# A change to a kernel

A Trainium2 kernel in Tile. Each change is traced through the code before it is run; then its result is given, and at the end why.

## The inputs

From the reference program:

~~~python
D_MODEL = 2048
BATCH = 1
SEQ = 256
DEPTH = 1
DEC_BATCH = 8
DEC_SEQ = 1
PAST_LEN = 2048
PAGE_SIZE = 128
N_META = 16
H_RET = 8
DK_RET = D_MODEL // H_RET
DV_RET = D_MODEL // H_RET
DK_HG = 128
H_HG = D_MODEL // DK_HG
DV_HG = D_MODEL // H_HG
D_FF = ((8 * D_MODEL // 3 + 127) // 128) * 128
CHUNK_RET = 128
CHUNK_HG = 64
N_PROJ = 10
ALPHA = (2 * DEPTH) ** 0.25
BETA = (8 * DEPTH) ** -0.25
LN_EPS = 1e-5
ROPE_BASE = 10000.0
kernel_name = "hybrid_retention_hgrn2_macaron_step"
_drawn_inputs = setup_inputs
def setup_inputs(seed: int = 0) -> dict:
    key = jax.random.key(seed)
    ks = jax.random.split(key, 21)
    f32 = jnp.float32
    sD = D_MODEL ** -0.5
    sF = D_FF ** -0.5
    def nrm(k, shape, scale):
        return jax.random.normal(k, shape, f32) * scale
    return {
        "x_prompt": nrm(ks[0], (BATCH, SEQ, D_MODEL), 1.0),
        "x_sample": nrm(ks[1], (DEC_BATCH, DEC_SEQ, D_MODEL), 1.0),
        "state_ret": nrm(ks[2], (DEPTH, DEC_BATCH, H_RET, DK_RET, DV_RET), 0.5),
        "state_hgrn": nrm(ks[3], (DEPTH, DEC_BATCH, H_HG, DK_HG, DV_HG), 0.5),
        "meta_tokens": nrm(ks[4], (N_META, D_MODEL), 1.0),
        "ln1_g": 1.0 + nrm(ks[5], (DEPTH, D_MODEL), 0.02),
        "ln1_b": nrm(ks[6], (DEPTH, D_MODEL), 0.02),
        "ffn1_w_gate": nrm(ks[7], (DEPTH, D_MODEL, D_FF), sD),
        "ffn1_w_up": nrm(ks[8], (DEPTH, D_MODEL, D_FF), sD),
        "ffn1_w_down": nrm(ks[9], (DEPTH, D_FF, D_MODEL), sF * BETA),
        "w_in": nrm(ks[10], (DEPTH, D_MODEL, N_PROJ * D_MODEL), sD),
        "hgrn_lb_logits": nrm(ks[11], (DEPTH + 1, D_MODEL), 0.1),
        "hgrn_norm_g": 1.0 + nrm(ks[12], (DEPTH, D_MODEL), 0.02),
        "w_out": nrm(ks[13], (DEPTH, D_MODEL, D_MODEL), sD * BETA),
        "ln2_g": 1.0 + nrm(ks[14], (DEPTH, D_MODEL), 0.02),
        "ln2_b": nrm(ks[15], (DEPTH, D_MODEL), 0.02),
        "ffn2_w_gate": nrm(ks[16], (DEPTH, D_MODEL, D_FF), sD),
        "ffn2_w_up": nrm(ks[17], (DEPTH, D_MODEL, D_FF), sD),
        "ffn2_w_down": nrm(ks[18], (DEPTH, D_FF, D_MODEL), sF * BETA),
        "ln3_g": 1.0 + nrm(ks[19], (DEPTH, D_MODEL), 0.02),
        "ln3_b": nrm(ks[20], (DEPTH, D_MODEL), 0.02),
    }
def setup_inputs(seed=0):
    import zlib
    import numpy as np
    out = dict(_drawn_inputs(seed))
    spreads = {}
    factors = {'hgrn_norm_g': 8.0, 'ln2_g': 2.744, 'ln2_b': 2.709, 'ln3_g': 2.912, 'ln3_b': 2.871}
    for name, (base, spread) in spreads.items():
        noise = np.random.default_rng([zlib.crc32(name.encode()), seed]).standard_normal(out[name].shape)
        drawn = base * np.exp(spread * noise) if base else spread * noise
        out[name] = __import__('jax').numpy.asarray(drawn.astype(out[name].dtype))
    for name, factor in factors.items():
        out[name] = (out[name] * factor).astype(out[name].dtype)
    return out
~~~

## The kernel

This version passes the check below. Parts that the changes do not touch are left out, as marked.

~~~python
import math
from contextlib import ExitStack
import numpy as np
import concourse.bass as bass
import concourse.tile as tile
from concourse import mybir
from concourse._compat import with_exitstack
F32 = mybir.dt.float32
F32R = mybir.dt.float32r
U8 = mybir.dt.uint8
AF = mybir.ActivationFunctionType
ALU = mybir.AluOpType
PSUM = bass.MemoryType.PSUM
DRAM = bass.MemoryType.DRAM
P = 128
D = 2048
KC = D // P
DFF = 5504
FC = DFF // P
NMETA, SEQ, NS = 16, 256, 8
LP = NMETA + SEQ
T = LP + NS
TL = T - NMETA
PAST = 2048
HR, HG = 8, 16
ALPHA = 2.0 ** 0.25
EPS = 1e-5
U = 8
WP = P + 4
XP = 296
XH = XP // 2
WARM = 11
PE_CENTRED = 9
EARLY = 3
KSC = 1.0 / 16.0
LEVELS = (1, 2, 4, 8, 16, 32, 64)
MASKED = 4
MASKS = {1: [0], 2: [1, MASKED], 4: [2], 8: [3, MASKED + 1]}
W_LEVEL = 6
SCORES = ((0, 0, SEQ, P), (SEQ, P - NMETA, 2 * P - P + NMETA, P), (2 * SEQ - P + NMETA, SEQ - NMETA, NMETA, LP - 2 * P))
NSC = SCORES[2][0] + SCORES[2][2]
GAMMA = [1.0 - 2.0 ** (-5.0 - h) for h in range(HR)]
def pairs(x):
    return x.rearrange("p (b a) -> p b a", a=2)
def apart(x):
    return x.rearrange("p (b a) -> p a b", a=2)
class Halves:
    def __init__(self, tile, half, n):
        self.parts = tile.rearrange("p (a b) -> p a b", b=half)[:, :, : n // 2]
        self.all = tile.rearrange("p (a b) -> p b a", b=half)
        self.n = n
    def __getitem__(self, cols):
        c0, c1, _ = cols.indices(self.n)
        return self.all[:, c0 // 2 : c1 // 2, :]
def ffn_up_groups():
    g = []
    for m in range(0, FC, 2):
        ms = list(range(m, min(m + 2, FC)))
        g.append([("g", x) for x in ms] + [("u", x) for x in ms])
    return g
def down_groups():
    return [[m] for m in range(KC)]
def out_groups():
    return [[0, 1, 2, 3]] + [[m] for m in range(4, KC)]
QKV_ORDER = ["f", "q_h", "i_h", "q_r", "k_r", "v_r"]
LIVE = {"q_r", "q_h", "g_r", "g_h", "a_r", "a_h"}
PART = {"q_r": 0, "k_r": 1, "v_r": 2, "g_r": 3, "q_h": 4, "f": 5, "i_h": 6, "g_h": 7, "a_r": 8, "a_h": 9}
def qkv_groups(u):
    gs = [[(n, 2 * u), (n, 2 * u + 1)] for n in QKV_ORDER]
    if u == 0:
        gs = [gs[0] + gs[1], gs[2] + gs[3]] + gs[4:]
    return gs
def gate_groups(u):
    gs = []
    for c in (2 * u, 2 * u + 1):
        gs.append([("g_r", c), ("a_r", c)])
        gs.append([("g_h", c), ("a_h", c)])
    return gs
def in_groups():
    gs = qkv_groups(0)
    for u in range(1, HR):
        gs = gs + qkv_groups(u) + gate_groups(u - 1)
    return gs + gate_groups(HR - 1)
def block_order(groups, nk):
    return [(k, m) for g in groups for k in range(nk) for m in g]
@with_exitstack
def trunk(ctx: ExitStack, tc: tile.TileContext, A, O):
    nc = tc.nc
    cst = ctx.enter_context(tc.tile_pool(name="cst", bufs=1))
    xp = ctx.enter_context(tc.tile_pool(name="xp", bufs=1))
    rp = ctx.enter_context(tc.tile_pool(name="rp", bufs=1))
    wp = ctx.enter_context(tc.tile_pool(name="wp", bufs=3))
    ps_a = ctx.enter_context(tc.tile_pool(name="ps_a", bufs=4, space=PSUM))
    ps_m = ctx.enter_context(tc.tile_pool(name="ps_m", bufs=4, space=PSUM))
    drp = ctx.enter_context(tc.tile_pool(name="drp", bufs=2, space=DRAM))
    ctx.enter_context(tc.manual_schedule(engines={mybir.EngineType.PE}))
    def acc_bank(name):
        return ps_a.tile([P, 512], F32, tag="acc", name=name)
    def mx_bank(name):
        return ps_m.tile([P, 512], F32, tag="mx", name=name)
    ident = cst.tile([P, P], F32, tag="ident", name="ident")
    ones = cst.tile([P, P], F32, tag="ones", name="ones")
    ones_r = cst.tile([P, P], F32R, tag="ones_r", name="ones_r")
    eps_l = cst.tile([P, 1], F32, tag="eps_l", name="eps_l")
    eps_h = cst.tile([P, 1], F32, tag="eps_h", name="eps_h")
    lnp = cst.tile([P, 6, KC], F32, tag="lnp", name="lnp")
    lbt = cst.tile([P, 2, KC], F32, tag="lbt", name="lbt")
    ngt = cst.tile([P, KC], F32, tag="ngt", name="ngt")
    lb = cst.tile([P, KC], F32, tag="lb", name="lb")
    olb = cst.tile([P, KC], F32, tag="olb", name="olb")
    dec = cst.tile([P, 3, HR], F32, tag="dec", name="dec")
    msk = cst.tile([P, MASKED + 2, 2 * P], U8, tag="msk", name="msk")
    lnb = cst.tile([P, 2, 2, KC], F32R, tag="lnb", name="lnb")
# ... lines 114 to 117 left out
    def turn(n):
        return tc.high_priority(offset=tc.tile_snap_priority() + 100 * (40 - n))
    def stream(w_dram, turns=False):
        n_units = w_dram.shape[0]
        state = {"u": -1, "j": U, "hi": None, "lo": None}
        def load(u):
            parts = [(0, U, None)]
            if turns and u < KC // 2:
                parts = [(0, U // 2, 1), (U // 2, U, 2)] if u == 0 else [(0, U, 2 * u + 2)]
            raw = wp.tile([P, U, P], F32, tag="raw", name=f"raw{u}", bufs=3)
            hi = wp.tile([P, U, WP], F32R, tag="whi", name=f"whi{u}")[:, :, :P]
            lo = wp.tile([P, U, WP], F32R, tag="wlo", name=f"wlo{u}")[:, :, :P]
            src = w_dram[u].rearrange("p (b c) -> p b c", b=U)
            for j0, j1, n in parts:
                with tc.high_priority() if n is None else turn(n):
                    nc.sync.dma_start(raw[:, j0:j1, :], src[:, j0:j1, :])
                    for j in range(j0, j1, 2 if n == 1 else j1 - j0):
                        jn = j + 2 if n == 1 else j1
                        nc.scalar.copy(hi[:, j:jn, :], raw[:, j:jn, :])
                    nc.vector.tensor_tensor(out=lo[:, j0:j1, :], in0=raw[:, j0:j1, :], in1=hi[:, j0:j1, :].bitcast(F32), op=ALU.subtract)
            return hi, lo
        def block():
            if state["j"] == U:
                state["u"] += 1
                assert state["u"] < n_units
                state["hi"], state["lo"] = load(state["u"])
                state["j"] = 0
            j = state["j"]
            state["j"] += 1
            return state["hi"][:, j, :], state["lo"][:, j, :]
        return block
    def dense(block, nk, outs, xhi, xlo, cols=slice(0, T), hook=None, parts_in_turn=False):
        n = len(outs)
        if isinstance(cols, slice):
            cols = [cols] * n
        for k in range(nk):
# ... lines 154 to 162 left out
            if hook is not None:
                hook(k)
    def split(hi, lo, x):
        if isinstance(hi, Halves):
            hi, lo, x = hi.parts, lo.parts, apart(x)
        nc.scalar.copy(hi, x)
        nc.vector.tensor_tensor(out=lo, in0=x, in1=hi.bitcast(F32), op=ALU.subtract)
    def sums(out, hilo, part=slice(None)):
        for i, x in enumerate(hilo):
            if isinstance(x, Halves):
                o, x = pairs(out), x[:]
            elif len(x.shape) == 3 and x[:, part].shape[1] == 2:
                o, x = pairs(out), x[:, part].rearrange("p a b -> p b a")
            else:
                o, x = out, x[:, part]
            nc.tensor.matmul(o, ones_r, x, start=i == 0, stop=i == 1)
    def mul(out, a, b):
        nc.vector.tensor_tensor(out=out, in0=a, in1=b, op=ALU.mult)
    def bias(b):
        return {} if b is None else {"bias": b}
    def mul_biased(out, o, b, x):
        if b is None:
            mul(out, x, o)
        else:
            nc.vector.scalar_tensor_tensor(out=out, in0=o, scalar=b, in1=x, op0=ALU.add, op1=ALU.mult)
    def add(out, a, b):
        nc.vector.tensor_tensor(out=out, in0=a, in1=b, op=ALU.add)
    def sub(out, a, b):
        nc.vector.tensor_tensor(out=out, in0=a, in1=b, op=ALU.subtract)
    def rsqrt(tile_of, sums, scale, eps):
        v = tile_of("rv")
        r = tile_of("rr")
        t = tile_of("rt")
        nc.scalar.activation(v, sums, AF.Identity, bias=eps, scale=scale)
        nc.scalar.activation(r, v, AF.Abs_reciprocal_sqrt)
        mul(t, r, r)
        nc.vector.scalar_tensor_tensor(out=t, in0=t, scalar=-0.5, in1=v, op0=ALU.mult, op1=ALU.mult)
        nc.vector.scalar_tensor_tensor(out=r, in0=t, scalar=1.5, in1=r, op0=ALU.add, op1=ALU.mult)
        return r
    xh = [None] * KC
    xl = [None] * KC
    def x_tiles(c, which, n=T):
        for x, nm in ((xh, "xh"), (xl, "xl")):
            x[c] = Halves(xp.tile([P, XP], F32R, tag=f"{nm}{c}", name=f"{nm}{which}_{c}"), XH, n)
    def row_tile(name, n=T):
        return rp.tile([P, n], F32, tag=name, name=name)
    class Norm:
        def __init__(self, which, n, whole, lead):
            self.which, self.n, self.whole, self.lead = which, n, whole, lead
            self.g, self.b = lnp[:, 2 * which - 2, :], lnp[:, 2 * which - 1, :]
            self.d, self.dx = [None] * KC, [None] * KC
            self.c, self.waiting = None, []
            if lead:
                self.bs = lnb[:, which - 1]
                split(self.bs[:, 0, :], self.bs[:, 1, :], self.b)
        def parts(self, x, *names):
            hilo = [Halves(rp.tile([P, T], F32R, tag=name, name=name), T // 2, self.n) for name in names]
            split(*hilo, x)
            return hilo
        def row(self, name):
            return row_tile(name)[:, : self.n]
        def residual(self, m, other, op):
            n = self.n
            a = ALPHA if self.whole else 2.0 * ALPHA
            self.dx[m] = dx = row_tile(f"d{m}", T + 2)
            self.d[m] = d = dx[:, :n]
            x0, o = xh[m].n - n, pairs(d)
            nc.vector.scalar_tensor_tensor(out=o, in0=xl[m][x0:].bitcast(F32), scalar=a, in1=pairs(other), op0=ALU.mult, op1=op)
            nc.vector.scalar_tensor_tensor(out=o, in0=xh[m][x0:].bitcast(F32), scalar=a, in1=o, op0=ALU.mult, op1=ALU.add)
            if self.lead:
                nc.gpsimd.memset(dx[:, n : n + 2], 1.0)
        def chunk(self, m, f):
            if self.d[m] is not None:
                add(self.d[m], self.d[m], f)
                self.shifted(m)
                return
            self.residual(m, f, ALU.add)
            if self.c is None:
                self.waiting.append(m)
            else:
                sub(self.d[m], self.d[m], self.c)
                self.shifted(m)
        def ahead(self, m):
            if self.c is not None:
                self.residual(m, self.c, ALU.subtract)
        def shift(self):
            n = self.n
            pc = mx_bank("pc")
            nc.tensor.matmul(pc[:, :n], ones, self.d[0], start=True, stop=True)
            self.c = self.row("lnc")
            nc.scalar.mul(self.c, pc[:, :n], 1.0 / P)
            self.s1, self.s2 = self.row("ls1"), self.row("ls2")
            for m in self.waiting:
                sub(self.d[m], self.d[m], self.c)
                self.shifted(m)
# ... lines 258 to 278 left out
        def stats(self):
            n = self.n
            p1, p2 = mx_bank("p1"), mx_bank("p2")
            sums(p1[:, :n], self.parts(self.s1, "rv", "rr"))
            sums(p2[:, :n], self.parts(self.s2, "rt", "lnq"))
            self.mean = self.row("lnc")
            nc.scalar.mul(self.mean, p1[:, :n], 1.0 / D)
            var = self.row("lnq")
            mul(var, self.mean, self.mean)
            nc.vector.scalar_tensor_tensor(out=var, in0=p2[:, :n], scalar=1.0 / D, in1=var, op0=ALU.mult, op1=ALU.subtract)
            self.r = rsqrt(self.row, var, 1.0, (eps_h if self.whole else eps_l))
        def first(self, block, outs, x0s):
            n = self.n
            def hook(k):
                if k == 5:
                    self.stats()
# ... lines 295 to 302 left out
        def second(self, block, outs, x0s, into=()):
            dense(block, KC, outs, xh, xl, [slice(x0, self.n + 2) for x0 in x0s])
            self.normalise()
            return self.corrected(outs, x0s, into)
        def corrected(self, outs, x0s, into=()):
            ys = []
            for i, (o, x0) in enumerate(zip(outs, x0s)):
                w = self.n - x0
                wgb = rp.tile([P, 2], F32, tag=f"wgb{i}", name="wgb")
# ... lines 312 to 320 left out
        def normalise(self):
            for c in range(KC):
                d, b = self.d[c], self.b[:, c : c + 1]
                x_tiles(c, self.which, self.n)
                nc.scalar.activation(xh[c].parts, apart(d), AF.Identity, bias=b)
                nc.vector.scalar_tensor_tensor(
                    out=xl[c].parts, in0=apart(d), scalar=b, in1=xh[c].parts.bitcast(F32), op0=ALU.add, op1=ALU.subtract)
        def finish(self, out):
# ... lines 329 to 351 left out
            yo = ctx.enter_context(tc.tile_pool(name="yo", bufs=1))
            for c0 in range(0, KC, 2):
                y = yo.tile([P, 2, n], F32, tag=f"y{c0}", name=f"y{c0}")
# ... lines 355 to 365 left out
    def ffn(i, block, w_dn, which, before=None):
        n = T if before is None else TL
        cols = slice(0, n)
        with tc.tile_pool(name=f"h{i}", bufs=1) as hp:
            hh, hl = [None] * FC, [None] * FC
            for gn, grp in enumerate(ffn_up_groups()):
# ... lines 372 to 379 left out
                for j in range(ng):
                    m = grp[j][1]
                    sg = hp.tile([P, n], F32, tag="sg", name=f"sg{m}", bufs=2)
# ... lines 383 to 385 left out
                    hh[m] = Halves(hp.tile([P, n], F32R, tag=f"hh{m}", name=f"hh{m}"), n // 2, n)
                    hl[m] = Halves(hp.tile([P, n], F32R, tag=f"hl{m}", name=f"hl{m}"), n // 2, n)
                    split(hh[m], hl[m], sg)
            if before is not None:
                warm = hp.tile([P, 1], F32, tag="warm", name="warm")
# ... lines 391 to 399 left out
    with tc.tile_pool(name="inp", bufs=2) as ip:
        def tokens(queue, c0, c1):
            x0 = ip.tile([P, c1 - c0, T], F32, tag=f"x0{c0}", name=f"x0{c0}", bufs=1)
            queue.dma_start(x0, A["x"][:, c0:c1, :])
            for c in range(c0, c1):
                x_tiles(c, 0)
                split(xh[c], xl[c], x0[:, c - c0, :])
        pw = mx_bank("pw")
        for _ in range(WARM):
# ... lines 409 to 415 left out
        mf = ip.tile([P, MASKED + 2, 2 * P], F32, tag="mf", name="mf", bufs=1)
        nc.sync.dma_start(mf[:, :MASKED, :], A["msk"])
        for i, mi in enumerate((1, 3)):
            part = ip.tile([P, 1], F32, tag=f"part{i}", name="part", bufs=1)
# ... lines 420 to 435 left out
    with tc.tile_pool(name="yp", bufs=1) as yp:
        def parts(pool, cs):
            for n, x in (("yh", yh), ("yl", yl)):
                for c in cs:
                    x[c] = Halves(pool.tile([P, TL], F32R, tag=f"{n}{c}", name=f"{n}{c}"), TL // 2, TL)
        yh, yl, ys = [None] * KC, [None] * KC, [None] * KC
        parts(yp, range(EARLY))
        with tc.tile_pool(name="mp", bufs=1) as mp:
            rows = {n: (r if isinstance(r, list) else [r]) for n, r in {
                "cos": "d0", "sin": "d1", "gs": ["d2", "d3"], "gt": ["d4", "d5"], "y": "d6", "rot": ["d7", "d8"],
                "sro": "d9", "osh": "d10", "osr": "d11", "T2": "d12", "T4": "d13", "sqh": "ls1", "sq2": "ls2", "kth": ["d14", "d15"], "hhi": "d14", "hlo": "d15", "pr0": "d14", "pr1": "d15", "pr2": "d10", "rhi": "ls2", "rlo": "lnc",
                "sqr": "lnq", "cen": "lnc", "rv": "rv", "rr": "rr", "rt": "rt",
            }.items()}
            def tmp(name, shape=(P, T), bufs=1, dt=F32, tag=None):
                if name in rows:
                    rows[name] = rows[name][1:] + rows[name][:1]
                    return rp.tile(list(shape), dt, tag=rows[name][-1], name=name)
                return mp.tile(list(shape), dt, tag=tag or name, name=name, bufs=bufs)
            mxl = mp.tile([P, KC], F32, tag="mxl", name="mxl")
# ... lines 455 to 485 left out
            def pump(_=None):
                for th in list(threads):
                    th[1] -= 1
                    if th[1] <= 0:
                        th[1] = next(th[0], None)
                        if th[1] is None:
                            threads.remove(th)
            def start(gen, wait):
                threads.append([gen, wait])
            def project(groups):
                for grp in groups:
# ... lines 497 to 511 left out
            def evacuate(n, c0, c1, o0, o1, b0, b1):
# ... lines 513 to 549 left out
                elif n in ("g_r", "g_h"):
# ... lines 551 to 564 left out
                    else:
# ... lines 566 to 568 left out
                        ys[c0] = y if c0 < EARLY else yp.tile([P, TL], F32, tag=f"y{c0}", name=f"y{c0}")
# ... lines 570 to 573 left out
            BLOCKS = ((0, P), (P, P), (2 * P, T - 2 * P))
            def upper_lower_upper(out, x):
                n = x.shape[0]
                nc.scalar.copy(out[:n], x)
                nc.scalar.copy(out[64 : 64 + n], x)
                sub(out[32 : 32 + n], x, out[:n].bitcast(F32))
            def upper_upper_lower(out, x):
                n = x.shape[0]
                nc.scalar.copy(out[:n], x)
                nc.scalar.copy(out[32 : 32 + n], x)
                sub(out[64 : 64 + n], x, out[:n].bitcast(F32))
            def rows_out(src, width, tag):
                scr = drp.tile([NS, width], F32, tag=tag + "d", name=tag + "d")
                nc.sync.dma_start(scr, src)
                return scr
            def alone(qd, q):
                for e in range(2):
                    nc.vector.tensor_copy(qd[:, :, 128 * e + e : 128 * e + 128 : 32], q[:, :, SEQ + 4 * e : SEQ + 4 * e + 4])
            def sample_columns(on, po, os):
                nc.tensor.transpose(po[:, 3 * P :], os, ident)
                nc.vector.tensor_copy(
                    on[:, SEQ:].rearrange("p (e j) -> p e j", e=2), po[:, 3 * P :].rearrange("p (j c) -> p c j", c=32)[:, 0:2, :])
            def mix_hg(u, f, k, q, v):
# ... lines 597 to 600 left out
                Q = tmp("Q", (P, 2, SEQ))
                K = tmp("K", (P, 2, LP))
# ... lines 603 to 610 left out
                def load(h):
                    sms.append(tmp("smh", (P, NS, P), bufs=2))
                    vbs.append(tmp("vbh", (P, NS, P), bufs=2))
                    nc.sync.dma_start(vbs[h], vrow[h].partition_broadcast(P))
                    nc.sync.dma_start(sms[h], A["sg"][2 * u + h])
                hilo = [tmp("prod" + t, (P, 3, SEQ), dt=F32R, tag=t, bufs=2) for t in ("smh", "vbh")]
                for i in range(3):
                    pr = tmp(f"pr{i}", (P, SEQ))
                    if i < 2:
                        mul(pr, q[:, i, :SEQ], k[:, i, NMETA:LP])
                    else:
                        mul(pr.rearrange("p (h c) -> p h c", h=2), Q[:, :, 1::2], K[:, :, NMETA::2])
                    split(hilo[0][:, i], hilo[1][:, i], pr)
                vt = tmp("vth", (P, 2, 2, P))
                vrow = []
                for h in range(2):
                    pt = mx_bank("pt")
                    for b in range(2):
                        nc.tensor.transpose(pt[:, b * P : (b + 1) * P], v[:, h, NMETA + b * P : NMETA + (b + 1) * P], ident)
# ... lines 630 to 633 left out
                    if h:
                        nc.scalar.copy(vsm[:64], x)
                        for c in range(2):
                            vrow.append(rows_out(vsm[32 * c + 24 : 32 * c + 32, :], P, f"vh{c}"))
                            upper_lower_upper(vm[:, c, :], x[32 * c : 32 * c + NMETA])
                    yield 1
                yield 9
                pd = mx_bank("pd")
                sums(pd, hilo, slice(0, 2))
                for h in range(2):
                    nc.vector.tensor_tensor(
                        out=acc[:, 2 * P * h : 2 * P * (h + 1)].rearrange("p (b c) -> p b c", b=2),
                        in0=pd.rearrange("p (b c h) -> p h b c", b=2, h=2)[:, h],
                        in1=ident.unsqueeze(1).to_broadcast([P, 2, P]), op=ALU.mult)
                Tt = f
                for s in LEVELS:
                    if s == 4:
                        for h in range(2):
                            pl = mx_bank("pl")
                            for b in range(2):
                                nc.tensor.matmul(
                                    pl[:, 192 * b : 192 * b + 192], K[:, h, NMETA + b * P : NMETA + b * P + P],
                                    Qm.rearrange("p i (x c) -> p i x c", x=4)[:, :, 2 * h + b, :], start=True, stop=True)
                            for i, (sl, mi) in enumerate(((4, MASKS[4][0]), (8, MASKS[8][0]), (8, MASKS[8][1]))):
                                nc.vector.copy_predicated(
                                    acc[:, 2 * P * h : 2 * P * (h + 1)].rearrange("p (b n t s) -> p b n t s", b=2, t=2, s=sl)[:, :, :, 1, :],
                                    msk[:, mi, :P].rearrange("p (b n s) -> p b n s", b=2, s=sl),
                                    pl[:, :384].rearrange("p (b i n s) -> p b i n s", b=2, i=3, s=sl)[:, :, i])
                    elif s != 8:
                        pl = mx_bank("pl")
                    if s == 1:
                        sums(pl[:, :SEQ], hilo, 2)
                    elif s == 2:
                        sums(pl, hilo)
                    for h in range(2 if s > 8 else 0):
                        for b in range(2):
                            k0, q0, o = NMETA + b * P, b * P, (2 * h + b) * s
                            if s == 64:
                                j = 64 * b
                                nc.tensor.matmul(
                                    pl[j : j + s, h * s : (h + 1) * s], K[:, h, k0 : k0 + s], Q[:, h, q0 + s : q0 + 2 * s],
                                    start=True, stop=True, tile_position=(0, j))
                            else:
                                for j in range(0, P, 2 * s):
                                    nc.tensor.matmul(
                                        pl[j : j + s, o : o + s], K[:, h, k0 + j : k0 + j + s],
                                        Q[:, h, q0 + j + s : q0 + j + 2 * s], start=True, stop=True, tile_position=(0, j))
                    if s == NMETA:
                        Tt = Tt[:, :, 1:]
                    k0 = 0 if s < NMETA else NMETA
                    n = LP - k0
                    nb = n // s
                    m = nb // 2
                    t2 = Tt[:, :, :nb].rearrange("p h (n t) -> p h n t", t=2)
                    kv = K[:, :, k0:].rearrange("p h (n t s) -> p h n t s", t=2, s=s)
                    qv = Q.rearrange("p h (n t s) -> p h n t s", t=2, s=s)
                    mq = SEQ // (2 * s)
                    mul(kv[:, :, :, 0, :], kv[:, :, :, 0, :], t2[:, :, :, 1].unsqueeze(3).to_broadcast([P, 2, m, s]))
                    if s != 4:
                        mul(qv[:, :, :, 1, :], qv[:, :, :, 1, :], t2[:, :, m - mq :, 0].unsqueeze(3).to_broadcast([P, 2, mq, s]))
                    Tn = tmp(f"T{2 * s}", (P, 2, m))
                    mul(Tn, t2[:, :, :, 0], t2[:, :, :, 1])
                    Tt = Tn
                    if s == 1:
                        q4 = Q.rearrange("p h (n t i) -> p h n t i", t=2, i=2)[:, :, :, 1, :]
                        hilo = [tmp("prod" + t, (P, 2, SEQ), dt=F32R, tag=t, bufs=2) for t in ("smh", "vbh")]
                        for j in range(2):
                            pr = tmp(f"pr{j}", (P, SEQ))
                            mul(pr.rearrange("p (h n i) -> p h n i", h=2, i=2), q4,
                                K[:, :, NMETA + j :: 4].unsqueeze(3).to_broadcast([P, 2, SEQ // 4, 2]))
                            split(hilo[0][:, j], hilo[1][:, j], pr)
                    if s == 2:
                        Qm = tmp("Qm", (P, 3, 2 * P), tag="smh", bufs=2)
                        qf = Q.rearrange("p h c -> p (h c)")
                        odd = [qf.rearrange("p (n t s) -> p n t s", t=2, s=sl)[:, :, 1, :] for sl in (4, 8)]
                        nc.scalar.copy(Qm[:, 0, :].rearrange("p (n s) -> p n s", s=4), odd[0])
                        t4 = Tt[:, :, NMETA // 4 :].rearrange("p h (n t) -> p h n t", t=2)[:, :, :, 0]
                        q4 = Q.rearrange("p h (n t s) -> p h n t s", t=2, s=4)[:, :, :, 1, :]
                        mul(q4, q4, t4.unsqueeze(3).to_broadcast([P, 2, 32, 4]))
                        nc.scalar.copy(Qm[:, 1, :].rearrange("p (n s) -> p n s", s=8), odd[1])
                        t4 = Tt[:, :, NMETA // 4 :].rearrange("p h (n t) -> p h n t", t=4)[:, :, :, 1]
                        mul(Qm[:, 2, :].rearrange("p (h n s) -> p h n s", h=2, s=8),
                            Q.rearrange("p h (n t s) -> p h n t s", t=2, s=8)[:, :, :, 1, :],
                            t4.unsqueeze(3).to_broadcast([P, 2, 16, 8]))
                    if s in (4, 8):
                        pass
                    elif s == 64:
                        for b in range(2):
                            nc.scalar.copy(
                                acc[:s, :].rearrange("p (h b n s) -> p h b n s", h=2, b=2, s=s)[:, :, b, 1, :],
                                pl[b * s : (b + 1) * s, : 2 * s].rearrange("p (h s) -> p h s", h=2))
                    elif s >= 16:
                        for j in range(0, 128 // s, 2):
                            nc.scalar.copy(
                                acc[j * s : (j + 1) * s, :].rearrange("p (x n s) -> p x n s", x=4, s=s)[:, :, j + 1, :],
                                pl[j * s : (j + 1) * s, : 4 * s].rearrange("p (x s) -> p x s", x=4))
                    else:
                        x = pl.rearrange("p (c j) -> p j c", j=2) if s == 2 else pl.rearrange("p (j c) -> p j c", j=2)
                        for j, mi in enumerate(MASKS[s]):
                            nc.vector.copy_predicated(
                                acc.rearrange("p (n t s) -> p n t s", t=2, s=s)[:, :, 1, :],
                                msk[:, mi, :].rearrange("p (n s) -> p n s", s=s),
                                x[:, j].rearrange("p (n s) -> p n s", s=s))
                    if s in (16, 32):
                        load(s // 32)
                    if s != 4:
                        yield W_LEVEL + 2 * (s <= 2 or u == 1) + calm
# ... lines 741 to 761 left out
                for h in range(2):
                    S = tmp("Sh", (P, 3, P), bufs=2)
# ... lines 764 to 785 left out
                def outputs(h):
# ... lines 787 to 798 left out
                    return hilo
                def norm(h, hilo):
                    pv = mx_bank("pv")
                    sums(pv[:, :TL], hilo)
                    r = rsqrt(lambda name: tmp(name, (P, TL)), pv[:, :TL], 1.0 / P, eps_h)
                    mul(on[:, h, :], on[:, h, :], r)
# ... lines 805 to 812 left out
            def centre(x):
                np_, n = x.shape[0], x.shape[1]
                m = tmp("cen", (P, n))[:np_]
                nc.vector.tensor_reduce(out=m, in_=x, op=ALU.add, axis=mybir.AxisListType.X)
                nc.vector.tensor_scalar(out=m, in0=m, scalar1=1.0 / 256, scalar2=None, op0=ALU.mult)
                nc.vector.tensor_tensor(out=x, in0=x, in1=m.unsqueeze(2).to_broadcast([np_, n, 256]), op=ALU.subtract)
            def mix_ret(u, q, k, v):
# ... lines 820 to 823 left out
                def load(e):
                    for c in range(2):
                        sms.append(tmp("smr", (P, 4, 256), bufs=4))
                        nc.sync.dma_start(sms[2 * e + c], A["sr"][u, c, :, 4 * e : 4 * e + 4, :])
                load(0)
                NB = BLOCKS[2][1]
# ... lines 830 to 858 left out
                def scores(out, b):
                    _, l0, n, nk = SCORES[b]
                    for c in range(2):
                        nc.tensor.matmul(
                            out[:nk, :n], k[:, c, b * P : b * P + nk], q[:, c, l0 : l0 + n], start=c == 0, stop=c == 1)
                for b in range(2):
                    scores(psc[:, SCORES[b][0] :], b)
                scr = dt
                c2 = SCORES[2][0]
                mul(scr[:, :c2], psc[:, :c2], dt[:, :c2])
                scrs = [scr[:, SCORES[0][0] : SCORES[1][0]], scr[:, SCORES[1][0] : c2], sc2]
                yield 2
                for c in range(2):
                    pst = mx_bank("psr")
                    f = slice(c * P, (c + 1) * P)
                    todo = [(ks[:, i, b, f], vs[:, j, b, :].rearrange("p (c f) -> p c f", c=2)) for b in range(2) for i, j in ((0, 0), (0, 1), (1, 0))]
                    todo.append((ks2[:, c, :], vs2))
# ... lines 876 to 883 left out
                vlast = vt2.rearrange("p c f -> p (c f)")[:NB]
                centre(vlast.unsqueeze(1))
                upper_lower_upper(vs2.rearrange("p c f -> p (c f)"), vlast)
                for e in range(2):
                    vb = tmp("vbr", (P, 4, 256))
                    nc.sync.dma_start(vb, vrow[4 * e : 4 * e + 4, :].partition_broadcast(P))
                    for c in range(2):
                        sm = sms[2 * e + c]
                        nc.scalar.mul(sm, sm, GAMMA[u])
                        for j in range(4):
                            t = LP + 4 * e + j
                            nc.vector.scalar_tensor_tensor(
                                out=sm[:, j, :], in0=vb[:, j, :], scalar=k[:, c, t : t + 1], in1=sm[:, j, :],
                                op0=ALU.mult, op1=ALU.add)
                        nc.sync.dma_start(O["srs"][u, c, :, 4 * e : 4 * e + 4, :], sm)
                    yield 1 + 4 * (1 - e)
                yield 18 + 2 * calm
                pq = mx_bank("pqr")
                scores(pq[:, 256:], 2)
                for e in range(2):
# ... lines 904 to 942 left out
        with tc.tile_pool(name="yq", bufs=1) as yq:
# ... lines 944 to 956 left out
def _pack(order, block):
    n = len(order)
    assert n % U == 0
    out = np.empty((n // U, P, U, P), np.float32)
    for i, (k, m) in enumerate(order):
        out[i // U, :, i % U, :] = block(k, m)
    return out.reshape(n // U, P, U * P)
# ... lines 964 to 982 left out
    msk = np.zeros((P, MASKED, 4, 64), np.float32)
    for li, s in enumerate(LEVELS[:MASKED]):
        nb = np.arange(64) // s
# ... lines 986 to 990 left out
def _features(a):
    a = np.asarray(a)
    return np.ascontiguousarray(np.moveaxis(a.reshape(a.shape[:-1] + (KC, P)), -1, 0))
def _layout(inp):
    I = {k: np.asarray(v) for k, v in inp.items()}
    A = _tables()
# ... lines 997 to 1004 left out
    def blk(w):
        return lambda k, m: w[k * P : (k + 1) * P, m * P : (m + 1) * P]
# ... lines 1007 to 1012 left out
    def in_block(k, m):
        n, c = m
        base = PART[n] * D
        rows = wi[k * P : (k + 1) * P]
        if n in ("q_r", "k_r"):
            h, e = divmod(c, 2)
            return rows[:, base + h * 256 + e : base + (h + 1) * 256 : 2]
        return rows[:, base + c * P : base + (c + 1) * P]
    A["w_in"] = _pack(block_order(in_groups(), KC), in_block)
    return A
_OUTS = {
# ... lines 1024 to 1029 left out
def kernel(**inputs):
# ... lines 1031 to 1034 left out
    A = {
        n: nc.dram_tensor(f"in_{n}", a.shape, mybir.dt.from_np(a.dtype), kind="ExternalInput").ap()
        for n, a in arrays.items()
    }
    O = {n: nc.dram_tensor(f"out_{n}", s, F32, kind="ExternalOutput").ap() for n, s in _OUTS.items()}
# ... lines 1040 to 1050 left out
~~~

## The check

Each version is built for the chip and then run in the instruction-level simulator with its race detector on. The run must end, and the outputs must be finite and agree with the reference within bounds. A version can fail by a data race, a semaphore race, a deadlock, NaN or inf, wrong values, a read of memory that it has not written, or a refusal by the build. The simulator fills memory that was never written with NaN and refuses most reads of bytes that still belong to an earlier tile. Tile gives a tile its slot at its first write; tiles of one tag take their slots in the order in which the code first writes them, while other ready work may be reordered; a deadlock over slots is found when the kernel is built. The race detector takes semaphore waits and drains, with what follows from them, as order. Queue order serves between TensorE's matmuls and transposes, except in the row-tile case below; on another engine it does not order a compute instruction's write after an earlier compute instruction's read, whatever the distance. It also counts as data races, when nothing orders them, two engines on one PSUM bank and 32-partition quadrant, reads included; two matmuls from different row tiles of one tiling mode into one bank and quadrant; and two Pool instructions in which different Q7 cores both read or both write the same 16 partitions, the cores being counted from each operand's start partition. A wait on an engine's compute instruction covers its earlier compute instructions. Most reads of SBUF or PSUM bytes last written under another tensor's name are refused, padding included.

## Change 1, to the kernel above

~~~diff
--- before.py
+++ after.py
@@ -35,7 +35,7 @@
 KSC = 1.0 / 16.0
 LEVELS = (1, 2, 4, 8, 16, 32, 64)
 MASKED = 4
-MASKS = {1: [0], 2: [1, MASKED], 4: [2], 8: [3, MASKED + 1]}
+MASKS = {1: [0], 2: [MASKED, 1], 4: [2], 8: [3, MASKED + 1]}
 W_LEVEL = 6
 SCORES = ((0, 0, SEQ, P), (SEQ, P - NMETA, 2 * P - P + NMETA, P), (2 * SEQ - P + NMETA, SEQ - NMETA, NMETA, LP - 2 * P))
 NSC = SCORES[2][0] + SCORES[2][2]
@@ -443,7 +443,7 @@
         with tc.tile_pool(name="mp", bufs=1) as mp:
             rows = {n: (r if isinstance(r, list) else [r]) for n, r in {
                 "cos": "d0", "sin": "d1", "gs": ["d2", "d3"], "gt": ["d4", "d5"], "y": "d6", "rot": ["d7", "d8"],
-                "sro": "d9", "osh": "d10", "osr": "d11", "T2": "d12", "T4": "d13", "sqh": "ls1", "sq2": "ls2", "kth": ["d14", "d15"], "hhi": "d14", "hlo": "d15", "pr0": "d14", "pr1": "d15", "pr2": "d10", "rhi": "ls2", "rlo": "lnc",
+                "sro": "d9", "osh": "d10", "osr": "d11", "T2": "d12", "T4": "d13", "sqh": "ls1", "sq2": "ls2", "kth": ["d14", "d15"], "hhi": "d14", "hlo": "d15", "rhi": "ls2", "rlo": "lnc",
                 "sqr": "lnq", "cen": "lnc", "rv": "rv", "rr": "rr", "rt": "rt",
             }.items()}
             def tmp(name, shape=(P, T), bufs=1, dt=F32, tag=None):
@@ -613,14 +613,64 @@
                     vbs.append(tmp("vbh", (P, NS, P), bufs=2))
                     nc.sync.dma_start(vbs[h], vrow[h].partition_broadcast(P))
                     nc.sync.dma_start(sms[h], A["sg"][2 * u + h])
-                hilo = [tmp("prod" + t, (P, 3, SEQ), dt=F32R, tag=t, bufs=2) for t in ("smh", "vbh")]
-                for i in range(3):
-                    pr = tmp(f"pr{i}", (P, SEQ))
-                    if i < 2:
-                        mul(pr, q[:, i, :SEQ], k[:, i, NMETA:LP])
-                    else:
-                        mul(pr.rearrange("p (h c) -> p h c", h=2), Q[:, :, 1::2], K[:, :, NMETA::2])
-                    split(hilo[0][:, i], hilo[1][:, i], pr)
+                Ts = {1: f}
+                def sides(s):
+                    k0 = 0 if s < NMETA else NMETA
+                    m = (LP - k0) // (2 * s)
+                    Tt = Ts[s] if k0 == 0 or s > NMETA else Ts[s][:, :, 1:]
+                    return k0, m, Tt[:, :, : 2 * m].rearrange("p h (n t) -> p h n t", t=2)
+                def scale_k(s):
+                    k0, m, t2 = sides(s)
+                    x = K[:, :, k0:].rearrange("p h (n t s) -> p h n t s", t=2, s=s)[:, :, :, 0, :]
+                    mul(x, x, t2[:, :, :, 1].unsqueeze(3).to_broadcast([P, 2, m, s]))
+                def odd(s):
+                    return Q.rearrange("p h (n t s) -> p h n t s", t=2, s=s)[:, :, :, 1, :]
+                def scale_q(s):
+                    _, m, t2 = sides(s)
+                    n = SEQ // (2 * s)
+                    mul(odd(s), odd(s), t2[:, :, m - n :, 0].unsqueeze(3).to_broadcast([P, 2, n, s]))
+                def join(s):
+                    _, m, t2 = sides(s)
+                    Ts[2 * s] = tmp(f"T{2 * s}", (P, 2, m))
+                    mul(Ts[2 * s], t2[:, :, :, 0], t2[:, :, :, 1])
+                def side_by_side(s):
+                    x = tmp("Qm", (P, 3, 2 * P), tag="smh", bufs=2)
+                    part = lambda i, s: x[:, i, :].rearrange("p (h n s) -> p h n s", h=2, s=s)
+                    nc.scalar.copy(part(0, s), odd(s))
+                    scale_q(s)
+                    nc.scalar.copy(part(1, 2 * s), odd(2 * s))
+                    k0 = NMETA // s
+                    t4 = Ts[s][:, :, k0 : k0 + SEQ // s].rearrange("p h (n t) -> p h n t", t=4)[:, :, :, 1]
+                    mul(part(2, 2 * s), odd(2 * s), t4.unsqueeze(3).to_broadcast([P, 2, SEQ // (4 * s), 2 * s]))
+                    return x
+                def blocks(x, s, own=None):
+                    x = x.rearrange("p i (x j c) -> p i x j c", x=4, j=4)
+                    for h in range(2):
+                        pl = mx_bank("pl")
+                        half = pl[:, : 2 * 80].rearrange("p (b c) -> p b c", b=2)
+                        for b in range(2):
+                            for j in range(0, P, 32):
+                                kk = K[:, h, NMETA + b * P + j : NMETA + b * P + j + 32]
+                                o = half[j : j + 32, b, :48].rearrange("p (i c) -> p i c", i=3)
+                                nc.tensor.matmul(o, kk, x[:, :, 2 * h + b, j // 32, :], start=True, stop=True, tile_position=(0, j))
+                                if own is not None:
+                                    nc.tensor.matmul(
+                                        half[j : j + 32, b, 48:], kk, own[:, h, b * P + j : b * P + j + 32],
+                                        start=True, stop=True, tile_position=(0, j))
+                        a = acc[:, 2 * P * h : 2 * P * (h + 1)]
+                        if own is not None:
+                            nc.vector.tensor_tensor(
+                                out=a.rearrange("p (b j c) -> p b j c", b=2, j=4),
+                                in0=half[:, :, 48:].unsqueeze(2).to_broadcast([P, 2, 4, 32]),
+                                in1=ident.rearrange("p (j c) -> p j c", j=4).unsqueeze(1).to_broadcast([P, 2, 4, 32]), op=ALU.mult)
+                        for i, (sl, mi) in enumerate(((s, MASKS[s][0]), (2 * s, MASKS[2 * s][0]), (2 * s, MASKS[2 * s][1]))):
+                            n = 16 // sl
+                            nc.vector.copy_predicated(
+                                a.rearrange("p (b j n t s) -> p b j n t s", b=2, j=4, t=2, s=sl)[:, :, :, :, 1, :],
+                                msk[:, mi, :P].rearrange("p (b j n s) -> p b j n s", b=2, j=4, s=sl),
+                                half[:, :, 16 * i : 16 * i + 16].rearrange("p b (n s) -> p b n s", s=sl).unsqueeze(2).to_broadcast([P, 2, 4, n, sl]))
+                join(1)
+                Q1 = side_by_side(1)
                 vt = tmp("vth", (P, 2, 2, P))
                 vrow = []
                 for h in range(2):
@@ -637,35 +687,24 @@
                             vrow.append(rows_out(vsm[32 * c + 24 : 32 * c + 32, :], P, f"vh{c}"))
                             upper_lower_upper(vm[:, c, :], x[32 * c : 32 * c + NMETA])
                     yield 1
-                yield 9
-                pd = mx_bank("pd")
-                sums(pd, hilo, slice(0, 2))
-                for h in range(2):
-                    nc.vector.tensor_tensor(
-                        out=acc[:, 2 * P * h : 2 * P * (h + 1)].rearrange("p (b c) -> p b c", b=2),
-                        in0=pd.rearrange("p (b c h) -> p h b c", b=2, h=2)[:, h],
-                        in1=ident.unsqueeze(1).to_broadcast([P, 2, P]), op=ALU.mult)
-                Tt = f
-                for s in LEVELS:
-                    if s == 4:
-                        for h in range(2):
-                            pl = mx_bank("pl")
-                            for b in range(2):
-                                nc.tensor.matmul(
-                                    pl[:, 192 * b : 192 * b + 192], K[:, h, NMETA + b * P : NMETA + b * P + P],
-                                    Qm.rearrange("p i (x c) -> p i x c", x=4)[:, :, 2 * h + b, :], start=True, stop=True)
-                            for i, (sl, mi) in enumerate(((4, MASKS[4][0]), (8, MASKS[8][0]), (8, MASKS[8][1]))):
-                                nc.vector.copy_predicated(
-                                    acc[:, 2 * P * h : 2 * P * (h + 1)].rearrange("p (b n t s) -> p b n t s", b=2, t=2, s=sl)[:, :, :, 1, :],
-                                    msk[:, mi, :P].rearrange("p (b n s) -> p b n s", b=2, s=sl),
-                                    pl[:, :384].rearrange("p (b i n s) -> p b i n s", b=2, i=3, s=sl)[:, :, i])
-                    elif s != 8:
-                        pl = mx_bank("pl")
-                    if s == 1:
-                        sums(pl[:, :SEQ], hilo, 2)
-                    elif s == 2:
-                        sums(pl, hilo)
-                    for h in range(2 if s > 8 else 0):
+                yield 10 + calm
+                blocks(Q1, 1, q)
+                scale_q(2)
+                join(2)
+                Q4 = side_by_side(4)
+                scale_k(1)
+                scale_k(2)
+                yield 2 * W_LEVEL - 1 + calm
+                blocks(Q4, 4)
+                join(4)
+                for s in (4, 8):
+                    scale_k(s)
+                scale_q(8)
+                join(8)
+                yield W_LEVEL + 4 + 2 * (u == 1) + calm
+                for s in LEVELS[MASKED:]:
+                    pl = mx_bank("pl")
+                    for h in range(2):
                         for b in range(2):
                             k0, q0, o = NMETA + b * P, b * P, (2 * h + b) * s
                             if s == 64:
@@ -678,66 +717,23 @@
                                     nc.tensor.matmul(
                                         pl[j : j + s, o : o + s], K[:, h, k0 + j : k0 + j + s],
                                         Q[:, h, q0 + j + s : q0 + j + 2 * s], start=True, stop=True, tile_position=(0, j))
-                    if s == NMETA:
-                        Tt = Tt[:, :, 1:]
-                    k0 = 0 if s < NMETA else NMETA
-                    n = LP - k0
-                    nb = n // s
-                    m = nb // 2
-                    t2 = Tt[:, :, :nb].rearrange("p h (n t) -> p h n t", t=2)
-                    kv = K[:, :, k0:].rearrange("p h (n t s) -> p h n t s", t=2, s=s)
-                    qv = Q.rearrange("p h (n t s) -> p h n t s", t=2, s=s)
-                    mq = SEQ // (2 * s)
-                    mul(kv[:, :, :, 0, :], kv[:, :, :, 0, :], t2[:, :, :, 1].unsqueeze(3).to_broadcast([P, 2, m, s]))
-                    if s != 4:
-                        mul(qv[:, :, :, 1, :], qv[:, :, :, 1, :], t2[:, :, m - mq :, 0].unsqueeze(3).to_broadcast([P, 2, mq, s]))
-                    Tn = tmp(f"T{2 * s}", (P, 2, m))
-                    mul(Tn, t2[:, :, :, 0], t2[:, :, :, 1])
-                    Tt = Tn
-                    if s == 1:
-                        q4 = Q.rearrange("p h (n t i) -> p h n t i", t=2, i=2)[:, :, :, 1, :]
-                        hilo = [tmp("prod" + t, (P, 2, SEQ), dt=F32R, tag=t, bufs=2) for t in ("smh", "vbh")]
-                        for j in range(2):
-                            pr = tmp(f"pr{j}", (P, SEQ))
-                            mul(pr.rearrange("p (h n i) -> p h n i", h=2, i=2), q4,
-                                K[:, :, NMETA + j :: 4].unsqueeze(3).to_broadcast([P, 2, SEQ // 4, 2]))
-                            split(hilo[0][:, j], hilo[1][:, j], pr)
-                    if s == 2:
-                        Qm = tmp("Qm", (P, 3, 2 * P), tag="smh", bufs=2)
-                        qf = Q.rearrange("p h c -> p (h c)")
-                        odd = [qf.rearrange("p (n t s) -> p n t s", t=2, s=sl)[:, :, 1, :] for sl in (4, 8)]
-                        nc.scalar.copy(Qm[:, 0, :].rearrange("p (n s) -> p n s", s=4), odd[0])
-                        t4 = Tt[:, :, NMETA // 4 :].rearrange("p h (n t) -> p h n t", t=2)[:, :, :, 0]
-                        q4 = Q.rearrange("p h (n t s) -> p h n t s", t=2, s=4)[:, :, :, 1, :]
-                        mul(q4, q4, t4.unsqueeze(3).to_broadcast([P, 2, 32, 4]))
-                        nc.scalar.copy(Qm[:, 1, :].rearrange("p (n s) -> p n s", s=8), odd[1])
-                        t4 = Tt[:, :, NMETA // 4 :].rearrange("p h (n t) -> p h n t", t=4)[:, :, :, 1]
-                        mul(Qm[:, 2, :].rearrange("p (h n s) -> p h n s", h=2, s=8),
-                            Q.rearrange("p h (n t s) -> p h n t s", t=2, s=8)[:, :, :, 1, :],
-                            t4.unsqueeze(3).to_broadcast([P, 2, 16, 8]))
-                    if s in (4, 8):
-                        pass
-                    elif s == 64:
+                    scale_k(s)
+                    scale_q(s)
+                    join(s)
+                    if s == 64:
                         for b in range(2):
                             nc.scalar.copy(
                                 acc[:s, :].rearrange("p (h b n s) -> p h b n s", h=2, b=2, s=s)[:, :, b, 1, :],
                                 pl[b * s : (b + 1) * s, : 2 * s].rearrange("p (h s) -> p h s", h=2))
-                    elif s >= 16:
+                    else:
                         for j in range(0, 128 // s, 2):
                             nc.scalar.copy(
                                 acc[j * s : (j + 1) * s, :].rearrange("p (x n s) -> p x n s", x=4, s=s)[:, :, j + 1, :],
                                 pl[j * s : (j + 1) * s, : 4 * s].rearrange("p (x s) -> p x s", x=4))
-                    else:
-                        x = pl.rearrange("p (c j) -> p j c", j=2) if s == 2 else pl.rearrange("p (j c) -> p j c", j=2)
-                        for j, mi in enumerate(MASKS[s]):
-                            nc.vector.copy_predicated(
-                                acc.rearrange("p (n t s) -> p n t s", t=2, s=s)[:, :, 1, :],
-                                msk[:, mi, :].rearrange("p (n s) -> p n s", s=s),
-                                x[:, j].rearrange("p (n s) -> p n s", s=s))
                     if s in (16, 32):
                         load(s // 32)
-                    if s != 4:
-                        yield W_LEVEL + 2 * (s <= 2 or u == 1) + calm
+                    yield W_LEVEL + 2 * (u == 1) + calm
+                Tt = Ts[2 * LEVELS[-1]]
                 on = tmp("on_h", (P, 2, TL), bufs=2)
                 on_h[u] = on
                 kts = []
@@ -867,7 +863,12 @@
                 c2 = SCORES[2][0]
                 mul(scr[:, :c2], psc[:, :c2], dt[:, :c2])
                 scrs = [scr[:, SCORES[0][0] : SCORES[1][0]], scr[:, SCORES[1][0] : c2], sc2]
-                yield 2
+                vbs = []
+                def spread(e):
+                    vbs.append(tmp("vbr", (P, 4, 256)))
+                    nc.sync.dma_start(vbs[e], vrow[4 * e : 4 * e + 4, :].partition_broadcast(P))
+                spread(0)
+                yield 4
                 for c in range(2):
                     pst = mx_bank("psr")
                     f = slice(c * P, (c + 1) * P)
@@ -884,20 +885,23 @@
                 vlast = vt2.rearrange("p c f -> p (c f)")[:NB]
                 centre(vlast.unsqueeze(1))
                 upper_lower_upper(vs2.rearrange("p c f -> p (c f)"), vlast)
+                gam = tmp("sro", (P, 1))
+                nc.gpsimd.memset(gam, GAMMA[u])
                 for e in range(2):
-                    vb = tmp("vbr", (P, 4, 256))
-                    nc.sync.dma_start(vb, vrow[4 * e : 4 * e + 4, :].partition_broadcast(P))
+                    vb = vbs[e]
                     for c in range(2):
                         sm = sms[2 * e + c]
-                        nc.scalar.mul(sm, sm, GAMMA[u])
+                        nc.scalar.activation(sm, sm, AF.Copy, scale=gam)
                         for j in range(4):
                             t = LP + 4 * e + j
                             nc.vector.scalar_tensor_tensor(
                                 out=sm[:, j, :], in0=vb[:, j, :], scalar=k[:, c, t : t + 1], in1=sm[:, j, :],
                                 op0=ALU.mult, op1=ALU.add)
                         nc.sync.dma_start(O["srs"][u, c, :, 4 * e : 4 * e + 4, :], sm)
-                    yield 1 + 4 * (1 - e)
-                yield 18 + 2 * calm
+                    if e == 0:
+                        spread(1)
+                    yield 1 + 5 * (1 - e)
+                yield 15 + 2 * calm
                 pq = mx_bank("pqr")
                 scores(pq[:, 256:], 2)
                 for e in range(2):
~~~

### Trace

1. Hunks in order.
 - `MASKS[2]` becomes `[MASKED, 1]`.
 - `pr0`, `pr1`, `pr2` leave `rows` (tags d14, d15, d10).
 - `mix_hg`: the product tiles on tags smh and vbh go. Helpers `sides`, `scale_k`, `odd`, `scale_q`, `join`, `side_by_side` and `blocks` come in. `Q1` is a `Qm` tile on tag smh.
 - The level loop is replaced by `blocks(Q1, 1, q)`, `blocks(Q4, 4)` and a loop over 16, 32, 64. It uses mx banks named `pl` and tiles T2 to T128.
 - `mix_ret`: `spread` issues the vbr load earlier, and the yield becomes 4.
 - `gam` goes on tag d9 (`sro`), and `nc.scalar.mul` becomes `activation(..., AF.Copy, scale=gam)`. Yields change.

2. Do the removed `pr` names leave a reader? Every printed use of `tmp(f"pr{i}")` is deleted. Tags d14, d15 and d10 keep their other users, with less pressure.

3. Shapes of the T chain.
 - s=1: `k0`=0, m=136, and `Ts[1]` is `f` cut to 272. T2 has 136 columns.
 - s=2: m=68. s=4: m=34, cut to 68. s=8: m=17, all 34. T16 has 17 columns.
 - s=16: `k0`=16 and m=8. The condition `k0 == 0 or s > NMETA` is false, so column 0 (the meta block) is dropped and 16 remain. T32 has 8 columns.
 - s=32: m=4. s=64: m=2.
 - `Tt = Ts[128]` has 2 columns, as the old last `Tn` had. Nothing is out of bounds.

4. Is each factor applied once, and in time?
 - The old order was Q scaled at 1, 2, 4, 8 and up, and K likewise.
 - New: `side_by_side(1)` copies odd(1) and scales Q at 1. `scale_q(2)` follows, then `side_by_side(4)` scales at 4, then `scale_q(8)`. The loop does 16, 32, 64. Each occurs once.
 - K stays unscaled through `blocks(Q1, 1, q)`, is scaled at 1 and 2 before `blocks(Q4, 4)`, and at 4 and 8 afterwards.
 - For s=4, K must run to the end of its block of 4, which it does.

5. Width-2 level inside `side_by_side(1)`.
 - odd(2) has shape [P,2,64,2], already scaled by level 1.
 - `t4` takes `f[16:272]` in groups of four at index 1: 64 values, the second token of each group.
 - A key at position 0 needs that factor, and a key at position 1 needs none. Part 2 therefore belongs to position 0 and part 1 to position 1.
 - At s=4, `t4` starts at column 4 and covers 64 columns in 16 groups. That agrees with the old arithmetic.

6. Do the masks fit?
 - In the old code j=0 was the product with `K[:, :, NMETA + 0 :: 4]` under mask 1, then j=1 under mask `MASKED`. So `MASKED` must pick keys at position 1.
 - The new order puts part 1 under `MASKED` and part 2 under mask 1. The assignment matches the algebra.
 - One suspicion remains. If mask 1 still contained the position 1 rows, its later write would replace the right values with ones carrying an extra `f`.
 - The code building `msk` from `part` is left out. The old order works whether the masks are disjoint or mask 1 covers both. The printed lines do not settle it.

7. Matmuls in `blocks`, first trip h=0, b=0, j=0.
 - `kk` is 128 by 32. The moving operand `x[:, :, 0, 0, :]` is 3 by 16, and the output is `half[0:32, 0, :48]`. The `own` output takes columns 48 to 80 with 32 columns.
 - Last trip h=1, b=1, j=96: x block 3, sub-block 3, rows 96 to 128, columns 80 to 160. The total is 160 fp32, inside one bank.
 - All tiles are column tiles at row 0. Several groups with `start=True` share a quadrant. The Trainium skill's PSUM page says the flag clears bits and not data, and no group here adds to another, so earlier outputs stay readable.

8. The diagonal.
 - `acc` is written over [P,2,4,32] from `half[:, :, 48:]` broadcast over j, times `ident`. Row p in block j keeps only its own column.
 - All 128 rows of columns 48 to 80 are written in all four quadrants, so no NaN meets a zero. The old diagonal used unscaled `q` and `k`. K is unscaled at this point, provided the left-out fill copies `k`, which the old level arithmetic requires. Every element of `acc` is written before the predicated copies.

9. `copy_predicated` shapes.
 - With sl=1: n=16, output [P,2,4,16,1]. Mask `:P` is 128 = 2·4·16. Data is [P,2,(4),16,1].
 - With sl=8: n=2, and 4·2·8 = 64 per b.
 - There are four written free dimensions. In the output, b, j and n fold together (strides 128, 32, 2·sl). The mask folds wholly. The data folds to strides 80, 0, 1 with counts 2, 4, 16: three dimensions. Acceptance depends on the builder folding them, and the Trainium skill does not say what it does. No printed line decides it.
 - Masked rows lie in their own 32-block, so the broadcast value is the right one.

10. Slots of smh.
 - Order is Q1, Q4, then smh of h=0 and h=1, with two buffers. Q1's last read is in `blocks(Q1...)`, ahead of `load(0)` in PE order. Q4's is in `blocks(Q4, 4)`, ahead of `load(1)`. No cycle appears. Tags T2 (d12) and T4 (d13) have single users.

11. `spread`.
 - vbr has one buffer. `spread(1)` comes after all reads of `vbs[0]` in program order, so its wait can be met.
 - `vrow` must exist before the new call. Its definition is left out, either in the earlier or the later gap. The old uses fit a scratch written before the `scores` helper, but this stays unverified.

12. `gam`.
 - The Pool memset writes all 128 partitions of [P,1] before ScalarE reads it under its own name. d9's other use as `sro` is left out. Both `gam` reads end within the e loop.
 - A [P,1] scale pointer is legal on ScalarE by the skill's activation page, and `GAMMA[u]` is the same constant.

13. Weighing. No printed line leads to a certain fault. The riskiest access is the second width-2 predicated write under mask 1, whose disjointness from `MASKED` is not printed. Its factor and key position are right by step 5. Next come the four-dimension predicated copy and the earlier `vrow` read. Overlapping masks would give wrong values. The forecast is a pass, with moderate confidence.

Verdict before the run: it passes the check (chance of passing: 62 in 100).

### Result

The version passed the check. It also gave the right result on a Trainium2 chip.

## Why change 1 passed

A near version read memory that it had not written, or went out of bounds:

~~~text
RuntimeError: Attempt to read data for psum tensor pl_9640 (id: 123) accessed memory that's potentially conflicting with
  - p1_8742 (line 100, id: 109)
  - pj_q_r0_8985 (line 100, id: 113)
~~~

From that version to this one (the hunks that bear on the fault; 4 others are left out):

~~~diff
--- before.py
+++ after.py
@@ -648,13 +648,13 @@
                     for h in range(2):
                         pl = mx_bank("pl")
-                        half = pl.rearrange("p (b c) -> p b c", b=2)
+                        half = pl[:, : 2 * 80].rearrange("p (b c) -> p b c", b=2)
                         for b in range(2):
                             for j in range(0, P, 32):
                                 kk = K[:, h, NMETA + b * P + j : NMETA + b * P + j + 32]
-                                o = half[j : j + 32, b, :192].rearrange("p (i c) -> p i c", i=3)[:, :, j // 2 : j // 2 + 16]
+                                o = half[j : j + 32, b, :48].rearrange("p (i c) -> p i c", i=3)
                                 nc.tensor.matmul(o, kk, x[:, :, 2 * h + b, j // 32, :], start=True, stop=True, tile_position=(0, j))
                                 if own is not None:
                                     nc.tensor.matmul(
-                                        half[j : j + 32, b, 192:224], kk, own[:, h, b * P + j : b * P + j + 32],
+                                        half[j : j + 32, b, 48:], kk, own[:, h, b * P + j : b * P + j + 32],
                                         start=True, stop=True, tile_position=(0, j))
                         a = acc[:, 2 * P * h : 2 * P * (h + 1)]
@@ -662,11 +662,12 @@
                             nc.vector.tensor_tensor(
                                 out=a.rearrange("p (b j c) -> p b j c", b=2, j=4),
-                                in0=half[:, :, 192:224].unsqueeze(2).to_broadcast([P, 2, 4, 32]),
+                                in0=half[:, :, 48:].unsqueeze(2).to_broadcast([P, 2, 4, 32]),
                                 in1=ident.rearrange("p (j c) -> p j c", j=4).unsqueeze(1).to_broadcast([P, 2, 4, 32]), op=ALU.mult)
                         for i, (sl, mi) in enumerate(((s, MASKS[s][0]), (2 * s, MASKS[2 * s][0]), (2 * s, MASKS[2 * s][1]))):
+                            n = 16 // sl
                             nc.vector.copy_predicated(
-                                a.rearrange("p (b n t s) -> p b n t s", b=2, t=2, s=sl)[:, :, :, 1, :],
-                                msk[:, mi, :P].rearrange("p (b n s) -> p b n s", b=2, s=sl),
-                                half[:, :, 64 * i : 64 * i + 64].rearrange("p b (n s) -> p b n s", s=sl))
+                                a.rearrange("p (b j n t s) -> p b j n t s", b=2, j=4, t=2, s=sl)[:, :, :, :, 1, :],
+                                msk[:, mi, :P].rearrange("p (b j n s) -> p b j n s", b=2, j=4, s=sl),
+                                half[:, :, 16 * i : 16 * i + 16].rearrange("p b (n s) -> p b n s", s=sl).unsqueeze(2).to_broadcast([P, 2, 4, n, sl]))
                 join(1)
                 Q1 = side_by_side(1)
~~~

The risky place is the VectorE read of `pl` in `blocks`. Each 32-row matmul must fill every PSUM column that the read takes from those rows.

Here `half[j : j + 32, b, :48]` receives three parts of 16 columns for each j of 0, 32, 64, 96 and both b. The read `half[:, :, 16 * i : 16 * i + 16]` takes those same columns on all 128 partitions. Columns 48 to 79 are likewise filled by the `own` matmul before the diagonal is formed. `unsqueeze(2).to_broadcast([P, 2, 4, n, sl])` presents the 16 columns to all four column blocks, and the predicate keeps the right one.

The near version placed each result at `j // 2 : j // 2 + 16` inside 64 columns, then read `half[:, :, 64 * i : 64 * i + 64]` whole. Rows 0 to 31 held only columns 0 to 15, and rows 96 to 127 only 48 to 63, so 48 of every 64 columns read were not written under `pl`. The message states a PSUM read of `pl_9640` that conflicts with `p1_8742` and `pj_q_r0_8985`; likely these are earlier holders of the bytes. A mask gives no cover: the operand is read in full. The deciding rule, that most reads of bytes last written under another tensor's name are refused, comes from the check's description and the message.

The trace in hindsight. The forecast was right. Steps 7 and 8 decided it: they list the columns filled per quadrant and close the diagonal read of columns 48 to 80 on all 128 rows. The same closure for columns 0 to 48 under the predicated copies, where the near version failed, follows from step 7's numbers but is never stated. Two details are false, and neither bears on the verdict. Step 12 speaks of both `gam` reads, but the loops over e and c make four, all inside the e loop. Step 10 gives d12 and d13 single users, which holds only among the names in `rows`, since `residual` also takes the tags `d{m}`. The result settles step 6: mask 1 applied last does not spoil position 1 keys. It settles step 9, since the builder accepts the broadcast predicated copy. It also settles step 11, where the left-out `vrow` exists before `spread(0)`, and step 12's use of d9 for `gam`. Steps 6, 11 and 12 rested on left-out lines. The near version's mask order is not printed.

To carry over. When per-quadrant matmuls fill a PSUM tile that a full-partition predicated copy then reads, compare the columns written in each 32-row quadrant with the whole read pattern, because the mask does not narrow the read.
